# A change to a kernel

A Trainium2 kernel in Tile for eight cores. Each change is traced through the code before it is run; then its result is given, and at the end why.

## The inputs

From the reference program:

~~~python
D_MODEL = 2048
BATCH = 1
SEQ = 256
DEPTH = 2
N_A = DEPTH // 2
N_B = DEPTH - N_A
DIFF_HEADS = 16
DIFF_HEAD_DIM = D_MODEL // DIFF_HEADS // 2
DIFF_V_DIM = 2 * DIFF_HEAD_DIM
SB_HEADS = 16
SB_HEAD_DIM = D_MODEL // SB_HEADS
D_FF = -(-8 * D_MODEL // (3 * 256)) * 256
N_BUCKETS = 32
MAX_DISTANCE = 128
Q_BLOCK = 128
RMS_EPS = 1e-5
kernel_name = "yoco_diff_stickbreaking_trunk"
_drawn_inputs = setup_float32
def setup_float32(seed: int = 0) -> dict:
    key = jax.random.key(0)
    ks = jax.random.split(key, 20)
    D, F = D_MODEL, D_FF
    f32 = jnp.float32
    def w(k, shape, fan_in):
        return jax.random.normal(k, shape, f32) * (fan_in ** -0.5)
    def gain(k, shape):
        return 1.0 + 0.02 * jax.random.normal(k, shape, f32)
    return {
        "x": jax.random.normal(ks[0], (BATCH, SEQ, D), f32),
        "rel_bias": 0.5 * jax.random.normal(ks[1], (N_BUCKETS, DIFF_HEADS), f32),
        "attn_norm_g": gain(ks[2], (DEPTH, D)),
        "ffn_norm_g": gain(ks[3], (DEPTH, D)),
        "diff_w_qkv": w(ks[4], (N_A, D, 3 * D), D),
        "diff_w_o": w(ks[5], (N_A, D, D), D),
        "diff_lambda_q1": 0.1 * jax.random.normal(ks[6], (N_A, DIFF_HEAD_DIM), f32),
        "diff_lambda_k1": 0.1 * jax.random.normal(ks[7], (N_A, DIFF_HEAD_DIM), f32),
        "diff_lambda_q2": 0.1 * jax.random.normal(ks[8], (N_A, DIFF_HEAD_DIM), f32),
        "diff_lambda_k2": 0.1 * jax.random.normal(ks[9], (N_A, DIFF_HEAD_DIM), f32),
        "diff_subln_g": gain(ks[10], (N_A, DIFF_V_DIM)),
        "kv_norm_g": gain(ks[11], (D,)),
        "sb_w_kv": w(ks[12], (D, 2 * D), D),
        "sb_w_q": w(ks[13], (N_B, D, D), D),
        "sb_w_o": w(ks[14], (N_B, D, D), D),
        "ffn_w_gate": w(ks[15], (DEPTH, D, F), D),
        "ffn_w_up": w(ks[16], (DEPTH, D, F), D),
        "ffn_w_down": w(ks[17], (DEPTH, F, D), F),
        "final_norm_g": gain(ks[18], (D,)),
    }
def setup_float32(seed=0):
    import zlib
    import numpy as np
    out = dict(_drawn_inputs(seed))
    spreads = {}
    factors = {'ffn_norm_g': 3.427,
     'diff_lambda_q1': 2.866,
     'diff_lambda_k2': 8.0,
     'diff_subln_g': 3.328,
     'kv_norm_g': 18.65,
     'final_norm_g': 8.072}
    for name, (base, spread) in spreads.items():
        noise = np.random.default_rng([zlib.crc32(name.encode()), seed]).standard_normal(out[name].shape)
        drawn = base * np.exp(spread * noise) if base else spread * noise
        out[name] = __import__('jax').numpy.asarray(drawn.astype(out[name].dtype))
    for name, factor in factors.items():
        out[name] = (out[name] * factor).astype(out[name].dtype)
    return out
def setup_inputs():
    return {k: jnp.asarray(v).astype(jnp.bfloat16) for k, v in setup_float32(0).items()}
~~~

## The kernel

This version passes the check below. Parts that the changes do not touch are left out, as marked.

~~~python
import math
import ml_dtypes
import numpy as np
import concourse.bass as bass
from concourse import mybir
AF = mybir.ActivationFunctionType
OP = mybir.AluOpType
AX = mybir.AxisListType
F32 = mybir.dt.float32
BF = mybir.dt.bfloat16
FH = mybir.dt.float16
ET = mybir.EngineType
MESH = ("core_a", "core_b", "hbm")
GROUPS = [list(range(8))]
EPS = 1e-5
SC = 2.0 ** -5
BIG = -1.0e30
N_BUCKETS = 32
MAX_DISTANCE = 128
def input_shard_spec():
    col3 = (None, None, MESH)
# ... lines 22 to 28 stand in the diff
        "sb_w_o": col3,
        "ffn_w_gate": col3,
        "ffn_w_up": col3,
        "ffn_w_down": col3,
# ... lines 33 to 54 left out
def kernel(tc, ins, outs):
    nc = tc.nc
    x = ins["x"]
    out = outs[0]
    pid = nc.sync.partition_id()
    tabs = np.zeros((128, 3, 128), np.float32)
    tabs[:, 0, :] = np.eye(128)
    tabs[:, 1, :] = np.eye(128)[::-1]
    qi = np.arange(128)
    tabs[:, 2, :] = np.where(qi[None, :] < qi[:, None], 0.0, BIG)
# ... lines 65 to 71 stand in the diff
        if len(prev_dma) >= n:
            tc.add_manual_dep(
                d.ins,
                prev_dma[-n].ins.name,
                mybir.DependencyInfo(mybir.DependencyClass.Sync, mybir.DependencyReason.DATA),
                reason="bounded prefetch",
            )
        prev_dma.append(d)
        return d
    with (
        tc.tile_pool(name="const", bufs=1) as cp,
        tc.tile_pool(name="weights", bufs=1) as wp,
        tc.tile_pool(name="gather", bufs=1) as gp,
        tc.tile_pool(name="work", bufs=2) as kp,
        tc.tile_pool(name="dram", bufs=1, space=bass.MemoryType.DRAM) as dp,
        tc.tile_pool(name="psum", bufs=1, space=bass.MemoryType.PSUM) as pp,
        tc.manual_schedule(engines={ET.PE, ET.SP, ET.DVE, ET.Activation, ET.Pool}),
    ):
        og = [gp.tile([128, 8, 256], FH, name=f"og{t}") for t in range(2)]
# ... lines 91 to 119 stand in the diff
        bias_b = cp.tile([33, 384], BF, name="bias_b")
        nc.scalar.dma_start(out=bias_b[:], in_=bias_d[:])
# ... lines 122 to 212 stand in the diff
        for t in range(2):
            nc.gpsimd.memset(asx[t][:], 0.0)
        kT = cp.tile([128, 2, 256], FH, name="kT")
        vN = [cp.tile([128, 256], FH, name=f"vN{t}") for t in range(2)]
# ... lines 217 to 223 stand in the diff
            return pp.tile([128, 512], F32, name="mm", tag="mm", bufs=3)
        def tpt(dt, n):
            return pp.tile([128, n], dt, name="tp", tag="tp", bufs=2)
        def sct():
            return pp.tile([128, 512], F32, name="sc", tag="sc", bufs=2)
        def avt():
            return pp.tile([128, 256], F32, name="av", tag="av", bufs=1)
        def setup_small():
            ps = tpt(BF, 32)
# ... lines 233 to 254 stand in the diff
            nc.gpsimd.tensor_tensor(lp[:, 1, :], lamv[:, 2, :], lamv[:, 3, :], op=OP.mult)
            ls = cp.tile([128, 2], F32, name="ls")
            for i in range(2):
                nc.scalar.activation(lp[:, i, :], lp[:, i, :], AF.Copy, accum_out=ls[:, i:i + 1])
            le = cp.tile([128, 2], F32, name="le")
            nc.scalar.activation(le[:], ls[:], AF.Exp)
            lam_init = 0.8 - 0.6 * math.exp(-0.3 * 0)
            nc.gpsimd.tensor_tensor(nlam[:], le[:, 1:2], le[:, 0:1], op=OP.subtract)
            nc.gpsimd.tensor_scalar(nlam[:], nlam[:], -lam_init, None, op0=OP.add)
        def rsqrt(ss, eps, name, n=1):
            r = kp.tile([128, n], F32, name=f"r{name}", tag=f"r{name}")
            if eps is not None:
                nc.gpsimd.tensor_scalar(ss, ss, eps, None, op0=OP.add)
            nc.gpsimd.tensor_tensor(r[:], ss, mhalf[:, 0:n], op=OP.pow)
            return r
        def bcast(r, name):
            ps = tpt(F32, 128)
            nc.tensor.matmul(ps[:], lhsT=r[:, 0:1].to_broadcast([128, 128]), rhs=identf, start=True, stop=True)
            rbc = kp.tile([128, 128], F32, name=f"rbc{name}", tag="rbc", bufs=4)
            nc.scalar.copy(rbc[:], ps[:])
            return rbc
        def bc2(ap, n):
            return ap.unsqueeze(1).to_broadcast([ap.shape[0], n, ap.shape[1]])
        def pair(ap):
            return ap.rearrange("p (a b) -> p a b", a=2)
        class Link:
            def __init__(self, cc):
                self.cc, self.n = cc, 0
            def send(self, dst, src, pat="R p f -> S p R f"):
                sem = self.cc.sems[self.n]
                self.n += 1
                inc = self.cc.remote_dma_broadcast_einops(dst, src, remote_sem=sem, repeat=pat)
                self.cc.wait_inc(sem, inc, acquire=[dst])
        link = [None]
        def send(*a):
            link[0].send(*a)
        def proj_T(w, rhs_of, ps):
            for m in range(2):
                for j in range(16):
                    nc.tensor.matmul(
                        ps[:, m * 128:(m + 1) * 128],
                        lhsT=w[:, j, m * 128:(m + 1) * 128],
                        rhs=rhs_of(j),
                        start=j == 0,
                        stop=j == 15,
                    )
        def proj_N(w, lhs_of, ps):
            for j in range(16):
                nc.tensor.matmul(ps[:, 0:256], lhsT=lhs_of(j), rhs=w[:, j, :], start=j == 0, stop=j == 15)
        rx, rxb = [None, None], [None, None]
# ... lines 305 to 325 stand in the diff
            rx[t] = rsqrt(s1[:], None, f"x{t}")
        def resid():
            for t in range(2):
# ... lines 329 to 335 stand in the diff
            rxb[t] = bcast(rx[t], f"x{t}")
            nc.vector.tensor_tensor(
                kT[:, :, t * 128:(t + 1) * 128], pair(ps[:, 0:256]), bc2(rxb[t][:], 2), op=OP.mult
            )
        def q0(t):
            ps = mmt()
            proj_T(wqkv0[0], lambda j: xT[:, j, t * 128:(t + 1) * 128], ps)
            for s in range(2):
                P = slice(64 * s, 64 * s + 64)
                nc.vector.scalar_tensor_tensor(
                    qz[P, t, :, s, :], pair(ps[P, 0:256]), 0.125, bc2(rxb[t][P, :], 2), op0=OP.mult, op1=OP.mult
                )
        def v0(t):
            ps = mmt()
            proj_N(wqkv0[2], lambda j: xT[:, j, t * 128:(t + 1) * 128], ps)
            nc.scalar.activation(vN[t][:], ps[:, 0:256], AF.Copy, scale=rx[t][:])
        a_sb = [[None, None], [None, None]]
        pend = {}
        def scores0_a(t):
            n = 128 * (t + 1)
            vs, es = [], []
            for m in range(2):
                ps = sct()
                v = ps[:].rearrange("p (s k) -> p s k", s=2)[:, :, 0:n]
                vs.append(v)
                for s in range(2):
# ... lines 362 to 369 stand in the diff
                    nc.scalar.activation(
                        e[:, s, 0:n], v[:, s, :], AF.Exp, bias=nmx[:, s:s + 1], accum_out=sm[:, s:s + 1]
                    )
                es.append((e, sm))
# ... lines 374 to 390 stand in the diff
            for kb in range(t + 1):
                nc.tensor.transpose(
                    ps[:, kb * 128:(kb + 1) * 128], a_sb[t][m][:, kb * 128:(kb + 1) * 128], identh
                )
            nc.scalar.copy(aT[:, 0:t + 1, :], ps[:, 0:128 * (t + 1)].rearrange("p (a b) -> p a b", b=128))
            return aT
        def av0_a(t):
            aTs = [transpose_a(t, m) for m in range(2)]
            ps = avt()
            ss = kp.tile([128, 2], F32, name="sso")
            junk = kp.tile([128, 2, 128], BF, name="junko")
            for m in range(2):
                M = slice(m * 128, (m + 1) * 128)
                for kb in range(t + 1):
                    nc.tensor.matmul(
# ... lines 406 to 434 stand in the diff
            return sq
        def send_stat(t, i, sq):
            st = tpt(F32, 4)
            for c in range(2):
                nc.tensor.matmul(st[:, 0:1], lhsT=sq[:, c, :], rhs=onesb[:], start=c == 0, stop=c == 1)
            sm = kp.tile([128, 1], F32, name="stat", tag="stat", bufs=3)
            nc.scalar.copy(sm[:], st[:, 0:1])
            send(stats[t][:, i, :], sm[:], "R p o -> S p (R o)")
        def recv_r(hs, name):
            ss = kp.tile([128, 1], F32, name="ssr")
            j8 = kp.tile([128, 8], F32, name="j8")
            nc.scalar.activation(j8[:], hs, AF.Copy, bias=EPS / 8192.0, accum_out=ss[:])
# ... lines 447 to 470 stand in the diff
                        ps[:, i * 128:(i + 1) * 128], lhsT=sl[:, j], rhs=hcol(hg[t], j), start=j == 0, stop=j == 15
                    )
                if i in hooks:
                    hooks[i]()
                if pb == 0 and i == 2:
                    st["rbc"] = bcast(recv_r(stats[t][:, si, :], f"f{t}"), f"f{t}")
            rbc = st["rbc"]
            p3 = ps[:].rearrange("p (s b) -> p s b", b=128)
            def swiglu(items):
                v = []
                for g, u, dst, P, n, tg in items:
                    z = kp.tile([128, 2, 128], F32, name="z" + tg, tag="za")
                    th = kp.tile([128, 2, 128], F32, name="th" + tg, tag="tha")
                    uu = kp.tile([128, 2, 128], F32, name="uu" + tg, tag="uua")
                    v.append((z[0:P, 0:n, :], th[0:P, 0:n, :], uu[0:P, 0:n, :]))
                    nc.vector.tensor_tensor(v[-1][0], g, bc2(rbc[0:P, :], n), op=OP.mult)
                    nc.scalar.activation(v[-1][1], v[-1][0], AF.Tanh, scale=0.5)
                for (g, u, dst, P, n, tg), (zz, tt, uv) in zip(items, v):
                    ub = rbc[0:P, :] if P == 128 else rbc[64:128, :]
                    nc.vector.scalar_tensor_tensor(uv, u, 0.5 * SC, bc2(ub, n), op0=OP.mult, op1=OP.mult)
                for (g, u, dst, P, n, tg), (zz, tt, uv) in zip(items, v):
                    nc.vector.scalar_tensor_tensor(zz, tt, 1.0, zz, op0=OP.add, op1=OP.mult)
                for (g, u, dst, P, n, tg), (zz, tt, uv) in zip(items, v):
                    nc.vector.tensor_tensor(dst, zz, uv, op=OP.mult)
            pat = "R p i f -> S p R i f"
            if pb != 1:
                asend = kp.tile([128, 2, 128], FH, name="asend", tag="asend", bufs=2)
                swiglu([(p3[:, 0:2, :], p3[:, 2:4, :], asend[:], 128, 2, "a")])
                send(ag[t][pb][:], asend[:], pat)
            else:
# ... lines 501 to 503 left out
                    (p3[0:64, 2:3, :], p3[64:128, 2:3, :], asend[0:64, 1:2, :], 64, 1, "c"),
                ])
                send(ag[t][1][:], asend[:], pat)
# ... lines 507 to 524 stand in the diff
                        rhs=a,
                        start=k == 0,
                        stop=k == 43,
# ... lines 528 to 563 stand in the diff
            oms = []
            for m in range(2):
                ps = sct()
                nc.tensor.matmul(
                    ps[:, 0:n], lhsT=qT1[:, m, t * 128:(t + 1) * 128], rhs=kT1[:, m, 0:n], start=True, stop=False
                )
                nc.tensor.matmul(ps[:, n - 128:n], lhsT=identb, rhs=maskb, start=False, stop=True)
                om = kp.tile([128, 256], F32, name="om", tag="esm")
                nc.scalar.activation(om[:, 0:n], ps[:, 0:n], AF.Sigmoid, scale=-1.0)
                oms.append(om)
            for m in range(2):
                om = oms[m]
                cum = kp.tile([128, 257], F32, name="cum")
                nc.gpsimd.memset(cum[:, n:n + 1], 1.0)
                nc.vector.tensor_tensor_scan(
                    cum[:, 0:n][:, ::-1], om[:, 0:n][:, ::-1], zer[:, 0:n], 1.0, op0=OP.mult, op1=OP.add
                )
                a = kp.tile([128, 256], FH, name="a_sb", tag="a_sb", bufs=4)
                nc.vector.tensor_tensor(a[:, 0:n], cum[:, 1:n + 1], cum[:, 0:n], op=OP.subtract)
                a_sb[t][m] = a
        def av1(t):
            aTs = [transpose_a(t, m) for m in range(2)]
            ps = avt()
            for m in range(2):
                M = slice(m * 128, (m + 1) * 128)
                for kb in range(t + 1):
                    nc.tensor.matmul(
# ... lines 591 to 619 stand in the diff
            for i in range(2):
                R = slice(4 * i, 4 * i + 4)
                nc.vector.tensor_scalar_mul(of[:, R, :], fg[t][:, R, 0:128].bitcast(FH), r[:])
                nc.sync.dma_start(
# ... lines 624 to 704 stand in the diff
~~~

## The check

Each version is built for the chip and then run in the instruction-level simulator with its race detector on. The run must end, and the outputs must be finite and agree with the reference within bounds. A version can fail by a data race, a semaphore race, a deadlock, NaN or inf, wrong values, a read of memory that it has not written, or a refusal by the build. The simulator fills memory that was never written with NaN and refuses most reads of bytes that still belong to an earlier tile. Tile gives a tile its slot at its first write; tiles of one tag take their slots in the order in which the code first writes them, while other ready work may be reordered; a deadlock over slots is found when the kernel is built.

## Change 1, to the kernel above

~~~diff
--- before.py
+++ after.py
@@ -22,7 +22,6 @@
     return {
         "rel_bias": (None, MESH),
         "ffn_norm_g": (None, MESH),
-        "kv_norm_g": (MESH,),
         "final_norm_g": (MESH,),
         "diff_w_o": col3,
         "sb_w_q": col3,
@@ -65,7 +64,7 @@
     tabs_d = nc.inline_tensor(tabs.astype(ml_dtypes.bfloat16), name="tabs")
     bias_d = nc.inline_tensor(_bias_table().astype(ml_dtypes.bfloat16), name="bias_onehot")
     prev_dma = []
-    depth = [3]
+    depth = [4]
     def wload(dst, src):
         d = nc.sync.dma_start(out=dst, in_=src)
         n = depth[0]
@@ -91,29 +90,28 @@
         hg = [gp.tile([128, 8, 128], F32, name=f"hg{t}") for t in range(2)]
         stats = [gp.tile([128, 3, 8], F32, name=f"stats{t}") for t in range(2)]
         ag = [[gp.tile([128, 8, n, 128], FH, name=f"ag{i}{t}") for i, n in enumerate((2, 2, 2))] for t in range(2)]
-        kq = [gp.tile([128, 2, 8, 128], F32, name=f"kq{t}") for t in range(2)]
-        kvg = [kq[t][:, 0] for t in range(2)]
-        qg = [kq[t][:, 1] for t in range(2)]
-        flat = [kq[t][:].rearrange("p a r f -> p (a r f)") for t in range(2)]
-        fg = [flat[t][:, 0:1032].rearrange("p (r f) -> p r f", r=8) for t in range(2)]
+        fg = [gp.tile([128, 8, 129], F32, name=f"fg{t}") for t in range(2)]
+        kvg = [fg[t][:, :, 0:128] for t in range(2)]
         early = wp.tile([128, 5, 2048], BF, name="early", tag="wd")
         xn = [early[:, t] for t in range(2)]
         xT = early[:, 2:4].rearrange("p a n -> p (a n)").bitcast(FH).rearrange("p (j n) -> p j n", j=16)
         junk = early[:, 4]
-        shared = [b[:] for t in range(2) for b in (og[t], hg[t], stats[t], *ag[t], kq[t])]
+        shared = [b[:] for t in range(2) for b in (og[t], hg[t], stats[t], *ag[t], fg[t])]
         def load_xn(t):
             for hf in range(2):
                 C = slice(hf * 1024, hf * 1024 + 1024)
                 wload(xn[t][:, C], x[0, t * 128:(t + 1) * 128, C])
-        load_xn(0)
         tabs_b = cp.tile([128, 3, 128], BF, name="tabs_b")
         nc.scalar.dma_start(out=tabs_b[:], in_=tabs_d[:])
+        load_xn(0)
         grow = cp.tile([32, 128], BF, name="grow")
-        grow2 = cp.tile([32, 128], BF, name="grow2")
+        grow2 = cp.tile([64, 128], BF, name="grow2")
         rb = cp.tile([33, 2], BF, name="rb")
+        warm = cp.tile([128, 128], BF, name="warm")
+        nc.vector.memset(warm[:], 1.0)
         nc.vector.memset(rb[:], 1.0)
         nc.vector.memset(grow[:], 0.0)
-        nc.vector.memset(grow2[:], 0.0)
+        nc.gpsimd.memset(grow2[:], 0.0)
         ag_ = ins["attn_norm_g"]
         fg_ = ins["ffn_norm_g"]
         nc.scalar.dma_start(out=grow[0:16, :], in_=ag_[0].rearrange("(a b) -> a b", b=128))
@@ -122,91 +120,81 @@
         nc.scalar.dma_start(out=rb[0:32, :], in_=ins["rel_bias"][:, :])
         w_qkv = ins["diff_w_qkv"][0].rearrange("(j p) n -> p j n", p=128)
         wqkv0 = [wp.tile([128, 16, 256], BF, name=f"wqkv0_{i}") for i in range(3)]
+        def load_cols(w, src, off, n):
+            st = 16 // n
+            for q in range(n):
+                js = slice(q * st, (q + 1) * st)
+                wload(w[:, js, :], src[:, js, off])
         def load_qkv(i):
-            for hf in range(2):
-                js = slice(hf * 8, hf * 8 + 8)
-                wload(wqkv0[i][:, js, :], w_qkv[:, js, bass.ds(pid * 256 + 2048 * i, 256)])
+            load_cols(wqkv0[i], w_qkv, bass.ds(pid * 256 + 2048 * i, 256), 2)
         xs = cp.tile([128, 2, 256], BF, name="xs")
+        lamv = cp.tile([128, 4, 64], BF, name="lamv")
+        gfin = cp.tile([128, 256], BF, name="gfin")
         load_qkv(1)
-        load_xn(1)
         load_qkv(0)
         load_qkv(2)
-        nc.sync.dma_start(
-            out=xs[:],
-            in_=x[0].rearrange("(t p) n -> p t n", p=128)[:, :, bass.ds(pid * 256, 256)],
-        )
-        nc.sync.dma_start(
-            out=grow2[8:10, :],
-            in_=ag_[1:2, bass.ds(pid * 256, 256)].rearrange("o (a b) -> (o a) b", b=128),
-        )
-        lamv = cp.tile([128, 4, 64], BF, name="lamv")
-        gfin = cp.tile([128, 256], BF, name="gfin")
+        load_xn(1)
+        wload(xs[:], x[0].rearrange("(t p) n -> p t n", p=128)[:, :, bass.ds(pid * 256, 256)])
         for i, n in enumerate(("q1", "k1", "q2", "k2")):
             nc.gpsimd.dma_start(out=lamv[:, i, :], in_=ins[f"diff_lambda_{n}"][:, :].to_broadcast([128, 64]))
         def late_loads():
-            nc.gpsimd.dma_start(out=grow2[0:2, :], in_=fg_[0].rearrange("(a b) -> a b", b=128))
-            nc.gpsimd.dma_start(out=grow2[2:4, :], in_=fg_[1].rearrange("(a b) -> a b", b=128))
-            nc.gpsimd.dma_start(out=grow2[4:6, :], in_=ins["kv_norm_g"][:].rearrange("(a b) -> a b", b=128))
-            nc.gpsimd.dma_start(out=grow2[6:7, :], in_=ins["diff_subln_g"][:, :])
+            rows = lambda ap: ap.rearrange("(a b) -> a b", b=128)
+            nc.gpsimd.dma_start(out=grow2[0:2, :], in_=rows(fg_[0]))
+            nc.gpsimd.dma_start(out=grow2[2:4, :], in_=rows(fg_[1]))
+            nc.gpsimd.dma_start(out=grow2[4:5, :], in_=ins["diff_subln_g"][:, :])
+            nc.gpsimd.dma_start(out=grow2[5:21, :], in_=rows(ins["kv_norm_g"][:]))
+            nc.gpsimd.dma_start(out=grow2[21:37, :], in_=rows(ag_[1]))
             nc.gpsimd.dma_start(
                 out=gfin[:], in_=ins["final_norm_g"][:].rearrange("(a b) -> a b", a=1).to_broadcast([128, 256])
             )
+        full = slice(0, 256)
         def load_o(src, name, tag):
             w = wp.tile([128, 16, 256], BF, name=name, tag=tag)
-            s = src[0].rearrange("(j p) n -> p j n", p=128)
-            for hf in range(2):
-                js = slice(hf * 8, hf * 8 + 8)
-                wload(w[:, js, :], s[:, js, :])
+            load_cols(w, src[0].rearrange("(j p) n -> p j n", p=128), full, 4)
             return w
+        wg1 = wp.tile([128, 16, 768], BF, name="wg1")
+        wg2 = wp.tile([128, 16, 640], BF, name="wg2")
         def load_gu(layer):
             g = ins["ffn_w_gate"][layer].rearrange("(j p) n -> p j n", p=128)
             u = ins["ffn_w_up"][layer].rearrange("(j p) n -> p j n", p=128)
-            ws = []
-            for nm, lo, hi, nq in (("a", 0, 384, 4), ("m", 640, 704, 1), ("b", 384, 640, 2)):
-                w = wp.tile([128, 16, 2, hi - lo], BF, name=f"wgu{nm}{layer}", tag=f"wgu{nm}")
-                for q in range(nq):
-                    js = slice(q * 16 // nq, (q + 1) * 16 // nq)
-                    wload(w[:, js, 0, :], g[:, js, lo:hi])
-                    wload(w[:, js, 1, :], u[:, js, lo:hi])
-                ws.append(w)
-            return ws
+            for w, d0, src, lo, hi, n in (
+                (wg1, 0, g, 0, 320, 4),
+                (wg2, 0, u, 0, 256, 4),
+                (wg2, 256, g, 320, 704, 8),
+                (wg1, 320, u, 256, 704, 8),
+            ):
+                load_cols(w[:, :, d0:d0 + hi - lo], src, slice(lo, hi), n)
         def load_down(layer):
-            w = wp.tile([128, 8, 5, 256], BF, name=f"wd{layer}", tag="wd")
-            wx = wp.tile([128, 4, 256], BF, name=f"wdx{layer}", tag="wdx")
             d = ins["ffn_w_down"][layer].rearrange("(r f) n -> r f n", r=8)
             for r in range(8):
-                wload(w[:, r], d[r, 0:640, :].rearrange("(i p) n -> p i n", p=128))
+                wload(wd[:, r, 0:2], d[r, 0:256, :].rearrange("(i p) n -> p i n", p=128))
+                wload(wd[:, r, 2:5], d[r, 320:704, :].rearrange("(i p) n -> p i n", p=128))
             dx = ins["ffn_w_down"][layer].rearrange("(s e f) n -> e f s n", e=2, f=704)
             for e in range(2):
-                wload(wx[e * 64:(e + 1) * 64], dx[e, 640:704])
-            return w, wx
+                wload(wdx[e * 64:(e + 1) * 64], dx[e, 256:320])
         wo0 = load_o(ins["diff_w_o"], "wo0", "wo0")
-        wgu0 = load_gu(0)
-        depth[0] = 2
+        load_gu(0)
         def load_l1():
             w_kv = ins["sb_w_kv"][:, :].rearrange("(j p) n -> p j n", p=128)
             wk1 = wp.tile([128, 16, 256], BF, name="wk1", tag="wqkv0_1")
             wv1 = wp.tile([128, 16, 256], BF, name="wv1", tag="wqkv0_2")
-            wk = lambda w, off: [
-                wload(w[:, 8 * hf:8 * hf + 8, :], w_kv[:, 8 * hf:8 * hf + 8, bass.ds(pid * 256 + off, 256)])
-                for hf in range(2)
-            ]
-            wk(wk1, 0)
+            load_cols(wk1, w_kv, bass.ds(pid * 256, 256), 4)
             wq1 = load_o(ins["sb_w_q"], "wq1", "wqkv0_0")
-            wk(wv1, 2048)
+            load_cols(wv1, w_kv, bass.ds(pid * 256 + 2048, 256), 4)
             return wk1, wv1, wq1
         identb, flipb, maskb = tabs_b[:, 0, :], tabs_b[:, 1, :], tabs_b[:, 2, :]
         identf_t = cp.tile([128, 128], F32, name="identf")
         identf = identf_t[:]
+        idsc = cp.tile([128, 128], F32, name="idsc")
         identh_t = cp.tile([128, 128], FH, name="identh")
         identh = identh_t[:]
         onesb = cp.tile([128, 1], BF, name="onesb")
         nc.vector.memset(onesb[:], 1.0)
-        mhalf = cp.tile([128, 2], F32, name="mhalf")
+        mhalf = cp.tile([128, 4], F32, name="mhalf")
         nc.vector.memset(mhalf[:], -0.5)
         zer = cp.tile([128, 256], F32, name="zer")
         nc.gpsimd.memset(zer[:], 0.0)
-        resT = cp.tile([128, 2, 256], F32, name="resT")
+        hv, sq, rgs = [None, None], [None, None], [None, None]
         qz = cp.tile([128, 2, 2, 2, 128], FH, name="qz")
         nc.gpsimd.memset(qz[:], 0.0)
         asx = [cp.tile([128, 2, 128], FH, name=f"asx{t}") for t in range(2)]
@@ -217,7 +205,7 @@
         kT1 = cp.tile([128, 2, 256], FH, name="kT1")
         qT1 = cp.tile([128, 2, 256], FH, name="qT1")
         vN1 = [cp.tile([128, 256], FH, name=f"vN1{t}") for t in range(2)]
-        gcol = cp.tile([128, 32], F32, name="gcol")
+        gcol = cp.tile([128, 64], F32, name="gcol")
         hank = cp.tile([128, 2, 256], BF, name="hank")
         nlam = cp.tile([128, 1], F32, name="nlam")
         def mmt():
@@ -233,22 +221,26 @@
             nc.tensor.transpose(ps[:], grow[:], identb[0:32, 0:32])
             nc.vector.tensor_scalar_mul(gcol[:, 0:16], ps[:, 0:16], SC)
         def setup_g2():
-            ps = tpt(BF, 32)
-            nc.tensor.transpose(ps[:], grow2[:], identb[0:32, 0:32])
-            nc.vector.tensor_scalar_mul(gcol[:, 16:26], ps[:, 0:10], SC)
-            nc.vector.tensor_scalar_mul(gcol[:, 22:23], gcol[:, 22:23], 0.8 / SC)
-        scr = dp.tile([2, 384], BF, name="scr")
+            ps = tpt(BF, 64)
+            nc.tensor.transpose(ps[:], grow2[:], identb[0:64, 0:64])
+            nc.scalar.activation(gcol[:, 16:20], ps[:, 0:4], AF.Copy, scale=SC)
+            nc.scalar.activation(gcol[:, 20:21], ps[:, 4:5], AF.Copy, scale=0.8)
+            nc.scalar.copy(gcol[:, 21:53], ps[:, 5:37])
         def setup_bias():
             ps = mmt()
             nc.tensor.matmul(ps[0:2, 0:384], lhsT=rb[:], rhs=bias_b[:], start=True, stop=True)
             cb = cp.tile([2, 384], BF, name="cb")
             nc.vector.tensor_copy(cb[:], ps[0:2, 0:384])
+            scr = dp.tile([2, 384], BF, name="scr")
             nc.gpsimd.dma_start(out=scr[:], in_=cb[:])
-        def setup_hank():
             for m in range(2):
                 row = scr[m:m + 1, 0:256]
                 src = bass.AP(tensor=row.tensor, offset=row.offset, ap=[[1, 128], [1, 256]])
                 nc.gpsimd.dma_start(out=hank[:, m, :], in_=src)
+        def warmup(n):
+            ps = sct()
+            for _ in range(n):
+                nc.tensor.matmul(ps[:, 0:128], lhsT=warm[:], rhs=warm[:], start=True, stop=True)
         def setup_lam():
             lp = cp.tile([128, 2, 64], F32, name="lp")
             nc.gpsimd.tensor_tensor(lp[:, 0, :], lamv[:, 0, :], lamv[:, 1, :], op=OP.mult)
@@ -305,21 +297,34 @@
         def xpose(t):
             T = slice(t * 128, (t + 1) * 128)
             ss = kp.tile([128, 2], F32, name="ssx")
-            for hf in range(2):
-                C = slice(hf * 1024, hf * 1024 + 1024)
-                nc.scalar.activation(
-                    junk[:, C], xn[t][:, C], AF.Square, scale=2048.0 ** -0.5 / 32.0, accum_out=ss[:, hf:hf + 1]
-                )
+            sc = 2048.0 ** -0.5 / 32.0
+            if t == 0:
+                for hf in range(2):
+                    C = slice(hf * 1024, hf * 1024 + 1024)
+                    nc.scalar.activation(junk[:, C], xn[t][:, C], AF.Square, scale=sc, accum_out=ss[:, hf:hf + 1])
             for q in range(4):
                 ps = tpt(BF, 512)
                 for i in range(4):
                     j = q * 4 + i
                     nc.tensor.transpose(ps[:, i * 128:(i + 1) * 128], xn[t][:, j * 128:(j + 1) * 128], identb)
-                nc.vector.tensor_tensor(
-                    xT[:, q * 4:q * 4 + 4, T],
-                    ps[:].rearrange("p (a b) -> p a b", a=4),
-                    gcol[:, q * 4:q * 4 + 4].unsqueeze(2).to_broadcast([128, 4, 128]),
-                    op=OP.mult,
+                if t == 0 or q % 2 == 0:
+                    nc.vector.tensor_tensor(
+                        xT[:, q * 4:q * 4 + 4, T],
+                        ps[:].rearrange("p (a b) -> p a b", a=4),
+                        gcol[:, q * 4:q * 4 + 4].unsqueeze(2).to_broadcast([128, 4, 128]),
+                        op=OP.mult,
+                    )
+                else:
+                    for i in range(4):
+                        j = q * 4 + i
+                        nc.scalar.activation(
+                            xT[:, j, T], ps[:, i * 128:(i + 1) * 128], AF.Copy, scale=gcol[:, j:j + 1]
+                        )
+            if t == 1:
+                nc.scalar.activation(junk[:, 0:1024], xn[t][:, 0:1024], AF.Square, scale=sc, accum_out=ss[:, 0:1])
+                nc.vector.tensor_tensor_reduce(
+                    junk[:, 1024:2048], xn[t][:, 1024:2048], xn[t][:, 1024:2048], sc * sc, 0.0,
+                    OP.mult, OP.add, ss[:, 1:2],
                 )
             s1 = kp.tile([128, 1], F32, name="ssx1")
             nc.gpsimd.tensor_scalar(s1[:], ss[:, 0:1], ss[:, 1:2], EPS / 1024.0, op0=OP.add, op1=OP.add)
@@ -329,7 +334,13 @@
                 ps = tpt(BF, 256)
                 for c in range(2):
                     nc.tensor.transpose(ps[:, c * 128:(c + 1) * 128], xs[:, t, c * 128:(c + 1) * 128], identb)
-                nc.scalar.copy(resT[:, :, t * 128:(t + 1) * 128], pair(ps[:]))
+                hv[t] = kp.tile([128, 2, 128], F32, name=f"hTx{t}", tag=f"hT{t}", bufs=2)
+                nc.scalar.copy(hv[t][:], pair(ps[:]))
+        def gained(t, g0):
+            rg = kp.tile([128, 2, 128], F32, name=f"rg{t}", tag=f"rg{t}", bufs=1)
+            for c in range(2):
+                nc.scalar.activation(rg[:, c, :], hv[t][:, c, :], AF.Copy, scale=gcol[:, g0 + c:g0 + c + 1])
+            rgs[t] = rg
         def k0(t):
             ps = mmt()
             proj_T(wqkv0[1], lambda j: xT[:, j, t * 128:(t + 1) * 128], ps)
@@ -362,8 +373,7 @@
                     nc.tensor.matmul(v[:, s, :], lhsT=flipb, rhs=hank[:, m, 256 - n:256], start=True, stop=False)
                     nc.tensor.matmul(v[:, s, :], lhsT=qz[:, t, m, s, :], rhs=kT[:, m, 0:n], start=False, stop=True)
                 nmx = kp.tile([128, 2], F32, name="nmx")
-                nc.vector.reduce_max(nmx[:], v, axis=AX.X)
-                nc.vector.tensor_scalar_mul(nmx[:], nmx[:], -1.0)
+                nc.vector.reduce_max(nmx[:], v, axis=AX.X, negate=True)
                 e = kp.tile([128, 2, 256], F32, name="esm")
                 sm = kp.tile([128, 2], F32, name="sm")
                 for s in range(2):
@@ -374,17 +384,23 @@
             pend["s", t] = es
         def scores0_b(t):
             n = 128 * (t + 1)
+            es = kp.tile([128, 2], F32, name="eps_s")
             for m in range(2):
                 e, sm = pend["s", t][m]
                 rs = kp.tile([128, 2], F32, name="rs")
-                nc.vector.reciprocal(rs[:], sm[:])
-                nc.vector.tensor_mul(rs[:, 1:2], rs[:, 1:2], nlam[:])
-                nc.vector.tensor_scalar_mul(e[:, 1, 0:n], e[:, 1, 0:n], rs[:, 1:2])
+                nc.vector.reciprocal(rs[:, 0:1], sm[:, 1:2])
+                nc.vector.scalar_tensor_tensor(
+                    rs[:, 1:2], rs[:, 0:1], sm[:, 0:1], nlam[:], op0=OP.mult, op1=OP.mult
+                )
                 a = kp.tile([128, 256], FH, name="a_sb", tag="a_sb", bufs=4)
                 nc.vector.scalar_tensor_tensor(
-                    a[:, 0:n], e[:, 0, 0:n], rs[:, 0:1], e[:, 1, 0:n], op0=OP.mult, op1=OP.add
+                    a[:, 0:n], e[:, 1, 0:n], rs[:, 1:2], e[:, 0, 0:n], op0=OP.mult, op1=OP.add
+                )
+                nc.gpsimd.tensor_scalar(
+                    es[:, m:m + 1], sm[:, 0:1], sm[:, 0:1], EPS, op0=OP.mult, op1=OP.mult
                 )
                 a_sb[t][m] = a
+            pend["e", t] = es
         def transpose_a(t, m):
             aT = kp.tile([128, 2, 128], FH, name="aT", tag="aT", bufs=3)
             ps = tpt(FH, 256)
@@ -406,29 +422,19 @@
                         ps[:, M], lhsT=aTs[m][:, kb, :], rhs=vN[kb][:, M], start=kb == 0, stop=kb == t
                     )
                 nc.scalar.activation(junk[:, m, :], ps[:, M], AF.Square, scale=128.0 ** -0.5, accum_out=ss[:, m:m + 1])
-            r = rsqrt(ss[:], EPS, f"o{t}", n=2)
+            nc.gpsimd.tensor_tensor(ss[:], ss[:], pend["e", t][:], op=OP.add)
+            pend["o", t] = (ps, rsqrt(ss[:], None, f"o{t}", n=2))
+        def av0_b(t):
+            ps, r = pend["o", t]
             on = kp.tile([128, 256], FH, name="on")
+            pt = tpt(FH, 256)
             for m in range(2):
                 M = slice(m * 128, (m + 1) * 128)
                 nc.vector.tensor_scalar_mul(on[:, M], ps[:, M], r[:, m:m + 1])
-            pend["o", t] = on
-        def av0_b(t):
-            on = pend["o", t]
-            pt = tpt(FH, 256)
-            for m in range(2):
-                M = slice(m * 128, (m + 1) * 128)
                 nc.tensor.transpose(pt[:, M], on[:, M], identh)
             osend = kp.tile([128, 256], FH, name="osend", tag="osend")
-            nc.vector.tensor_scalar_mul(osend[:], pt[:], gcol[:, 22:23])
+            nc.vector.tensor_scalar_mul(osend[:], pt[:], gcol[:, 20:21])
             send(og[t][:], osend[:])
-        def scale_h(hT, g0, name):
-            msg_w = kp.tile([128, 128], F32, name=f"msg{name}", tag=f"msg{name}")
-            msg = msg_w[:].bitcast(FH)
-            for c in range(2):
-                nc.vector.tensor_scalar_mul(
-                    msg[:, c * 128:(c + 1) * 128], hT[:, c, :], gcol[:, g0 + c:g0 + c + 1]
-                )
-            return msg_w
         def square_h(hT):
             sq = kp.tile([128, 2, 128], BF, name="sq")
             nc.scalar.activation(sq[:], hT[:], AF.Square, scale=2048.0 ** -0.5 / 32.0)
@@ -447,24 +453,31 @@
             return rsqrt(ss[:], None, name)
         def hcol(g, j):
             return g[:, j // 2, (j % 2) * 64:(j % 2) * 64 + 64].bitcast(FH)
-        def oproj(t, w, res, g0, name):
+        def new_msg(t):
+            m = kp.tile([128, 128], F32, name=f"msg{t}", tag=f"msg{t}")
+            return m, m[:].bitcast(FH)
+        def oproj(t, w, g0, name):
             ps = mmt()
             proj_T(w, lambda j: og[t][:, j // 2, (j % 2) * 128:(j % 2) * 128 + 128], ps)
+            mw, msg = new_msg(t)
+            for c in range(2):
+                C = slice(c * 128, (c + 1) * 128)
+                nc.vector.scalar_tensor_tensor(
+                    msg[:, C], ps[:, C], gcol[:, g0 + c:g0 + c + 1], rgs[t][:, c, :], op0=OP.mult, op1=OP.add
+                )
+            send(hg[t][:], mw[:])
             hT = kp.tile([128, 2, 128], F32, name=f"hT{name}", tag=f"hT{t}", bufs=2)
-            nc.vector.tensor_tensor(hT[:], pair(ps[:, 0:256]), res, op=OP.add)
-            msg = scale_h(hT, g0, "h")
-            sq = square_h(hT)
-            send(hg[t][:], msg[:])
-            return hT, sq
-        def ffn_in(t, si, ws, pb, st, hooks={}):
-            wa, wm, wb = ws
+            nc.vector.tensor_tensor(hT[:], pair(ps[:, 0:256]), hv[t][:], op=OP.add)
+            hv[t] = hT
+            sq[t] = square_h(hT)
+        def ffn_in(t, si, pb, st, hooks={}):
             ps = mmt()
             if pb == 0:
-                slots = [wa[:, :, gu, i * 128:(i + 1) * 128] for gu in range(2) for i in range(2)]
+                slots = [wg1[:, :, 0:128], wg1[:, :, 128:256], wg2[:, :, 0:128], wg2[:, :, 128:256]]
             elif pb == 1:
-                slots = [wa[:, :, 0, 256:384], wa[:, :, 1, 256:384], wm[:].rearrange("p j a b -> p j (a b)")]
+                slots = [wg2[:, :, 256:384], wg1[:, :, 384:512], wg1[:, :, 256:384]]
             else:
-                slots = [wb[:, :, gu, i * 128:(i + 1) * 128] for gu in range(2) for i in range(2)]
+                slots = [wg2[:, :, 384:512], wg2[:, :, 512:640], wg1[:, :, 512:640], wg1[:, :, 640:768]]
             for i, sl in enumerate(slots):
                 for j in range(16):
                     nc.tensor.matmul(
@@ -507,18 +520,22 @@
         def tail_shift(t):
             v = ag[t][1][:, :, 1, :].rearrange("p (s e) f -> p s e f", e=2)
             nc.vector.tensor_copy(v[64:128, :, 0, :], v[0:64, :, 1, :])
-        def act_tiles(t, w, wx):
+        def act_tiles(t):
             for pb, lst in ((0, (0, 1)), (1, (2,)), (2, (3, 4))):
                 for r in range(8):
                     for n, i in enumerate(lst):
-                        yield ag[t][pb][:, r, n, :], w[:, r, i, :]
+                        yield ag[t][pb][:, r, n, :], wd[:, r, i, :]
                 if pb == 1:
                     for s in range(4):
-                        yield ag[t][1][:, 2 * s, 1, :], wx[:, s, :]
-        def down_T(t, w, wx, hT, name, hook=None):
+                        yield ag[t][1][:, 2 * s, 1, :], wdx[:, s, :]
+        def scaled(t):
+            hs = kp.tile([128, 256], F32, name=f"hs{t}", tag=f"rg{t}", bufs=1)
+            nc.scalar.activation(hs[:], hv[t][:].rearrange("p a b -> p (a b)"), AF.Copy, scale=SC)
+            rgs[t] = hs
+        def down_T(t, name, hook=None):
             ps = mmt()
             for c in range(2):
-                for k, (a, ww) in enumerate(act_tiles(t, w, wx)):
+                for k, (a, ww) in enumerate(act_tiles(t)):
                     nc.tensor.matmul(
                         ps[:, c * 128:(c + 1) * 128],
                         lhsT=ww[:, c * 128:(c + 1) * 128],
@@ -528,36 +545,42 @@
                     )
                 if c == 0 and hook:
                     hook()
+            mw, msg = new_msg(t)
+            nc.vector.tensor_tensor(msg, ps[:, 0:256], rgs[t][:], op=OP.add)
+            send(kvg[t], mw[:])
             h2 = kp.tile([128, 2, 128], F32, name=f"hT{name}", tag=f"hT{t}", bufs=2)
             nc.vector.scalar_tensor_tensor(
-                h2[:], pair(ps[:, 0:256]), 1.0 / SC, hT[:], op0=OP.mult, op1=OP.add
+                h2[:], pair(ps[:, 0:256]), 1.0 / SC, hv[t][:], op0=OP.mult, op1=OP.add
             )
-            mk = scale_h(h2, 20, "h")
-            send(kvg[t], mk[:])
-            mq = scale_h(h2, 24, "q")
-            send(qg[t], mq[:])
-            return h2, square_h(h2)
+            hv[t] = h2
+            sq[t] = square_h(h2)
+        def gain_w(w, g0, js):
+            for j in js:
+                if j % 2:
+                    nc.vector.tensor_scalar_mul(w[:, j, :].bitcast(FH), w[:, j, :], gcol[:, g0 + j:g0 + j + 1])
+                else:
+                    nc.scalar.activation(
+                        w[:, j, :].bitcast(FH), w[:, j, :], AF.Copy, scale=gcol[:, g0 + j:g0 + j + 1]
+                    )
         st1 = [{}, {}]
-        def k1(t, hook=None):
+        def k1_mm(t):
+            st1[t]["k"] = mmt()
+            proj_T(wk1.bitcast(FH), lambda j: hcol(kvg[t], j), st1[t]["k"])
+        def q1_mm(t):
+            st1[t]["q"] = mmt()
+            proj_T(wq1.bitcast(FH), lambda j: hcol(kvg[t], j), st1[t]["q"])
+        def kq1_out(t):
             T = slice(t * 128, (t + 1) * 128)
-            ps = mmt()
-            proj_T(wk1, lambda j: hcol(kvg[t], j), ps)
-            if hook:
-                hook()
             r = recv_r(stats[t][:, 1, :], f"a{t}")
             st1[t]["r"] = r
-            st1[t]["rbc"] = bcast(r, f"a{t}")
-            nc.vector.tensor_tensor(kT1[:, :, T], pair(ps[:, 0:256]), bc2(st1[t]["rbc"][:], 2), op=OP.mult)
-        def q1(t):
-            T = slice(t * 128, (t + 1) * 128)
-            ps = mmt()
-            proj_T(wq1, lambda j: hcol(qg[t], j), ps)
+            rbc = bcast(r, f"a{t}")
+            nc.vector.tensor_tensor(kT1[:, :, T], pair(st1[t]["k"][:, 0:256]), bc2(rbc[:], 2), op=OP.mult)
             nc.vector.scalar_tensor_tensor(
-                qT1[:, :, T], pair(ps[:, 0:256]), 128 ** -0.5, bc2(st1[t]["rbc"][:], 2), op0=OP.mult, op1=OP.mult
+                qT1[:, :, T], pair(st1[t]["q"][:, 0:256]), 128 ** -0.5, bc2(rbc[:], 2), op0=OP.mult, op1=OP.mult
             )
         def v1(t):
             ps = mmt()
-            proj_N(wv1, lambda j: hcol(kvg[t], j), ps)
+            proj_N(wv1.bitcast(FH), lambda j: hcol(kvg[t], j), ps)
             nc.scalar.activation(vN1[t][:], ps[:, 0:256], AF.Copy, scale=st1[t]["r"][:])
         def scores1(t):
             n = 128 * (t + 1)
@@ -591,29 +614,24 @@
                         ps[:, M], lhsT=vN1[kb][:, M], rhs=aTs[m][:, kb, :], start=kb == 0, stop=kb == t
                     )
             osend = kp.tile([128, 256], FH, name="osend", tag="osend")
-            nc.vector.tensor_copy(osend[:], ps[:])
+            nc.scalar.copy(osend[:], ps[:])
             send(og[t][:], osend[:])
-        def h_natural(hT, name):
-            ps = tpt(F32, 256)
+        def down_final(t):
+            ps = mmt()
             for c in range(2):
-                nc.tensor.transpose(ps[:, c * 128:(c + 1) * 128], hT[:, c, :], identf)
-            hn = kp.tile([128, 256], F32, name="hnat")
-            nc.scalar.copy(hn[:], ps[:])
-            return hn
-        def down_final(t, w, wx, hn):
-            ps = mmt()
-            for k, (a, ww) in enumerate(act_tiles(t, w, wx)):
-                nc.tensor.matmul(ps[:, 0:256], lhsT=a, rhs=ww, start=k == 0, stop=k == 43)
-            h4 = kp.tile([128, 256], F32, name="h4", tag="za")
-            nc.vector.scalar_tensor_tensor(h4[:], ps[:, 0:256], 1.0 / SC, hn[:], op0=OP.mult, op1=OP.add)
+                nc.tensor.matmul(
+                    ps[:, c * 128:(c + 1) * 128], lhsT=hv[t][:, c, :], rhs=idsc[:], start=c == 0, stop=False
+                )
+            for k, (a, ww) in enumerate(act_tiles(t)):
+                nc.tensor.matmul(ps[:, 0:256], lhsT=a, rhs=ww, start=False, stop=k == 43)
             msg_w = kp.tile([128, 129], F32, name="msgf", tag="msgf")
             msg = msg_w[:].bitcast(FH)
             junk = kp.tile([128, 256], BF, name="junkf", tag="tha")
             nc.scalar.activation(
-                junk[:], h4[:], AF.Square, scale=2048.0 ** -0.5 / 32.0, accum_out=msg_w[:, 128:129]
+                junk[:], ps[:, 0:256], AF.Square, scale=2048.0 ** -0.5 / 32.0 / SC, accum_out=msg_w[:, 128:129]
             )
-            nc.vector.scalar_tensor_tensor(msg[:, 0:256], h4[:], SC, gfin[:], op0=OP.mult, op1=OP.mult)
-            send(fg[t], msg_w[:])
+            nc.vector.tensor_tensor(msg[:, 0:256], ps[:, 0:256], gfin[:], op=OP.mult)
+            send(fg[t][:], msg_w[:])
         def finish(t):
             r = recv_r(fg[t][:, :, 128:129].rearrange("p r o -> p (r o)"), f"z{t}")
             of = og[t][:].bitcast(BF)
@@ -624,81 +642,89 @@
                     out=out[0, t * 128:(t + 1) * 128, i * 1024:(i + 1) * 1024].rearrange("p (r f) -> p r f", r=4),
                     in_=of[:, R, :],
                 )
-        with tc.collective(replica_groups=GROUPS, shared_outs=shared, sems=32) as cc:
+        with tc.collective(replica_groups=GROUPS, shared_outs=shared, sems=30) as cc:
             link[0] = Link(cc)
-            hv, sq = [None, None], [None, None]
-            def res0(t):
-                return resT[:, :, t * 128:(t + 1) * 128]
+            warmup(26)
             setup_small()
             xpose(0)
             setup_bias()
-            nc.vector.tensor_copy(identf, identb)
-            nc.vector.tensor_copy(identh, identb)
+            nc.gpsimd.tensor_copy(identf, identb)
+            nc.gpsimd.tensor_copy(identh, identb)
+            nc.gpsimd.tensor_scalar(idsc[:], identb, SC, None, op0=OP.mult)
             k0(0)
-            setup_hank()
             late_loads()
-            xpose(1)
+            setup_lam()
             q0(0)
-            setup_lam()
             scores0_a(0)
             scores0_b(0)
             v0(0)
             av0_a(0)
-            k0(1)
+            xpose(1)
             setup_g2()
             av0_b(0)
+            k0(1)
             q0(1)
             resid()
+            gained(0, 16)
             scores0_a(1)
-            hv[0], sq[0] = oproj(0, wo0, res0(0), 16, "a1")
+            oproj(0, wo0, 16, "a1")
             scores0_b(1)
             v0(1)
-            wd0, wdx0 = load_down(0)
             wk1, wv1, wq1 = load_l1()
+            wd = wp.tile([128, 8, 5, 256], BF, name="wd", tag="wd")
+            wdx = wp.tile([128, 4, 256], BF, name="wdx")
+            load_down(0)
             send_stat(0, 0, sq[0])
+            gained(1, 16)
             av0_a(1)
             st = [{}, {}]
-            def oproj_mid(t, w, res, g0, name):
-                hv[t], sq[t] = oproj(t, w, res, g0, name)
-            ffn_in(0, 0, wgu0, 0, st[0], {0: lambda: av0_b(1)})
-            ffn_in(0, 0, wgu0, 1, st[0], {0: lambda: oproj_mid(1, wo0, res0(1), 16, "b1")})
+            ffn_in(0, 0, 0, st[0], {0: lambda: av0_b(1)})
+            ffn_in(0, 0, 1, st[0], {0: lambda: oproj(1, wo0, 16, "b1")})
             wo1 = load_o(ins["sb_w_o"], "wo1", "wo0")
             send_stat(1, 0, sq[1])
-            ffn_in(0, 0, wgu0, 2, st[0])
-            ffn_in(1, 0, wgu0, 0, st[1])
-            ffn_in(1, 0, wgu0, 1, st[1])
+            ffn_in(0, 0, 2, st[0])
+            scaled(0)
+            scaled(1)
+            ffn_in(1, 0, 0, st[1])
+            gain_w(wk1, 21, range(0, 16))
+            ffn_in(1, 0, 1, st[1])
             tail_shift(0)
-            ffn_in(1, 0, wgu0, 2, st[1])
-            wgu1 = load_gu(1)
-            hv[0], sq[0] = down_T(0, wd0, wdx0, hv[0], "a2")
+            gain_w(wq1, 37, range(0, 16))
+            ffn_in(1, 0, 2, st[1])
+            load_gu(1)
+            gain_w(wv1, 21, range(0, 16))
+            down_T(0, "a2")
             tail_shift(1)
-            hv[1], sq[1] = down_T(1, wd0, wdx0, hv[1], "b2", lambda: send_stat(0, 1, sq[0]))
-            wd1, wdx1 = load_down(1)
-            k1(0, lambda: send_stat(1, 1, sq[1]))
-            q1(0)
+            nc.scalar.activation(mhalf[:, 2:3], mhalf[:, 0:1], AF.Sigmoid)
+            down_T(1, "b2", lambda: send_stat(0, 1, sq[0]))
+            load_down(1)
+            gained(0, 18)
+            k1_mm(0)
+            send_stat(1, 1, sq[1])
+            q1_mm(0)
+            kq1_out(0)
+            v1(0)
             scores1(0)
-            v1(0)
+            k1_mm(1)
+            gained(1, 18)
             av1(0)
-            k1(1)
-            q1(1)
-            hv[0], sq[0] = oproj(0, wo1, hv[0][:], 18, "a3")
+            q1_mm(1)
+            kq1_out(1)
+            v1(1)
             scores1(1)
-            send_stat(0, 2, sq[0])
-            v1(1)
+            oproj(0, wo1, 18, "a3")
             av1(1)
             st = [{}, {}]
-            ffn_in(0, 2, wgu1, 0, st[0])
-            ffn_in(0, 2, wgu1, 1, st[0], {0: lambda: oproj_mid(1, wo1, hv[1][:], 18, "b3")})
+            ffn_in(0, 2, 0, st[0], {0: lambda: send_stat(0, 2, sq[0])})
+            ffn_in(0, 2, 1, st[0], {0: lambda: oproj(1, wo1, 18, "b3")})
             send_stat(1, 2, sq[1])
-            ffn_in(0, 2, wgu1, 2, st[0])
-            hn = [h_natural(hv[0], "a"), None]
-            ffn_in(1, 2, wgu1, 0, st[1])
-            ffn_in(1, 2, wgu1, 1, st[1])
+            ffn_in(0, 2, 2, st[0])
+            ffn_in(1, 2, 0, st[1])
+            ffn_in(1, 2, 1, st[1])
             tail_shift(0)
-            ffn_in(1, 2, wgu1, 2, st[1])
-            hn[1] = h_natural(hv[1], "b")
-            down_final(0, wd1, wdx1, hn[0])
+            ffn_in(1, 2, 2, st[1])
+            down_final(0)
             tail_shift(1)
-            down_final(1, wd1, wdx1, hn[1])
+            down_final(1)
             finish(0)
             finish(1)
~~~

### Trace

1. The hunks in order:
 - The `kv_norm_g` shard entry goes, so the full 2048 arrive. `depth` is 4 throughout.
 - `kq` becomes `fg` [128,8,129], with `kvg` a view of it and `qg` gone. `grow2` grows to 64 rows, and `warm` is new.
 - Loads go through `load_cols`. `wg1`/`wg2` replace the wgu tiles, and `wd`/`wdx` become single tiles. `gcol` has 64 columns, `mhalf` 4, `idsc` is new, `resT` goes.
 - `setup_g2` is re-indexed, hank is merged into `setup_bias`, and `warmup` takes a `sc` slot.
 - `xpose(1)` is split between ACT and DVE, with a `tensor_tensor_reduce`. `hv`, `gained` and `scaled` use tags hT{t} and rg{t}.
 - `scores0_b` leaves out a division, and `av0_a`/`av0_b` move the normalisation.
 - `oproj` and `down_T` send the message first. `gain_w` scales weights in place, and k1/q1 are split.
 - `down_final` adds the residual on PE. `sems` is 30 and the main order changes.

2. Semaphores: are 30 enough, at one per `send`? og takes 2+2, hg 2+2, stats 2×3=6, ag 2 layers×2×3=12, kvg 2, fg 2. The sum is 30. The old count had two `qg` sends more, 32, so the constant follows.

3. Gate/up layout. `wg1` holds g[0:320] at 0:320 and u[256:704] at 320:768. `wg2` holds u[0:256] at 0:256 and g[320:704] at 256:640.
 - pb 0: `wg1[0:256]`=g[0:256], `wg2[0:256]`=u[0:256].
 - pb 1: `wg2[256:384]`=g[320:448], `wg1[384:512]`=u[320:448], and `wg1[256:384]`=g[256:320]|u[256:320].
 - pb 2: `wg2[384:640]`=g[448:704], `wg1[512:768]`=u[448:704].

 `load_down` puts rows 0:256 in i=0,1, rows 320:704 in i=2..4 and rows 256:320 in `wdx`. Each activation block meets its own rows.

4. Gain columns. `grow2` rows: 0-3 ffn gains, 4 subln, 5-20 kv, 21-36 attn layer 1. `gcol[:,16:20]` is scaled by SC, column 20 by 0.8, and `gcol[:,21:53]` copies `ps[:,5:37]`, so kv is 21..36 and attn is 37..52. `gain_w(wk1,21)`, `(wq1,37)` and `(wv1,21)` match. Row j holds features j*128+p, as `w[:, j, :]` does, and `hcol` gives core j//2, half j%2, the same feature. Rows 37..63 hold the gpsimd memset. `av0_b` now reads column 20, written by `setup_g2` before it.

5. In-place `gain_w`: could a write overtake a read? Input and output are the same bytes element by element, both two bytes wide. In the two-port mode the Trainium skill's VectorE page warns of partial overlap between shifted operands; here the shift is zero. Values are about 0.022 times 18.65, well inside fp16. The matmuls read `wk1.bitcast(FH)`, the bytes just written. A bitcast on the tile itself rather than on a slice is new in the printed lines, and its support cannot be seen.

6. Message scale. `down_T` used `1.0 / SC` on `ps`, so `ps` is SC·down. `scaled` gives SC·h, and the sum is SC·h2. The statistic uses `2048.0 ** -0.5 / 32.0`, the same SC, so `r` cancels it. In `oproj`, ps·gcol + hv·gcol equals the old (ps+hv)·gcol.

7. `scores0_b`: a = e0 + e1·(sm0·nlam/sm1) is sm0 times the old value. The mean square grows by sm0², and `es` adds EPS·sm0² through `pend["e", t]` before the power, so `r` cancels sm0 exactly. `es` column m pairs with `ss` column m. Row sums reach at most 256, so fp16 `a` stays finite.

8. `down_final`: does the `c == 1` start=False matmul add onto stale data? The Trainium skill's PSUM page says a first matmul clears the bits of the whole 2 KiB bank over its quadrants. c=0 covers 128 partitions, so columns 128:256 have clear bits and c=1 overwrites. The 44 tiles then add to both halves. lhsT=hv (feature by token) and rhs=SC·identity give token by feature, SC·h, in fp32 on both sides as in `bcast`. The Square scale is divided by SC and msg drops its SC factor; both agree.

9. In the same place ACT squares `ps` while DVE multiplies `ps`: two engines read one bank, which the PSUM page calls a collision, reads included. Tile orders any same-bank pair of engines within a tensor, and both name the same `mm` tile, so the pair is serialized.

10. Does a fast core's final send into `fg[t]` hit a slow core still reading `kvg[t]`? `down_final` needs layer-1 ag from every core. A slow core sends it only after its ffn matmuls, which stand behind `v1(1)` on PE, and matmuls complete in program order. The same chain covers og (av1 needs kvg from all), hg, and ag, whose layer-0 readers in `down_T` precede the sender's layer-1 statistics and hg.

11. Slots.
 - mm (3): k, q and v for t=0, then k, q and v for t=1; each reuse follows `kq1_out` or the `vN1` copy in code.
 - av (1): `av0_b(0)` reads before `av0_a(1)` writes.
 - rg{t} (1): `gained`, `oproj`, `scaled`, `down_T`, `gained` alternate writer and last reader.
 - hT{t} (2): hTa2 reuses hTx0's slot after `oproj` has read it.
 - `wd` takes `early`'s slot after `v0(1)`, the last reader of `xT`, earlier in code.
 - The SP queue then waits on earlier work: wo1 on `oproj(1)`, `load_gu(1)` on `ffn_in(1, 0, 2)`. No cycle forms.

12. Space: the wgu tiles were 24576+4096+16384=45056 bytes, and `wg1`+`wg2` are 24576+20480=45056. kq to fg frees about 8 KB and resT 2 KB; rg replaces hnat. The total shrinks.

13. First reads and small operands. `warm` is memset before `warmup`, and its PSUM result is never read. `mhalf[:, 2:3]` is overwritten by the Sigmoid, but `rsqrt` reads only columns 0:2. `nlam` comes from `setup_lam`, before `scores0_b(0)`. The hank read stays within scr: 127+255=382 of 384, each row 384 long. Stats for layer 1, t=0 are sent in hook 0, before the receive at i == 2. The gpsimd copies to identf, identh and idsc touch SBUF only.

14. `tensor_tensor_reduce` with `sc * sc` gives the sum of x²·sc² into `ss[:, 1:2]`, the ACT half's scale, with in0 and in1 in one quadrant. The Trainium skill does not say how the builder treats this call, nor `negate=True`; nothing printed contradicts either.

15. Forecast: layout, scales, semaphore count and slot order all close. The riskiest new access is the shared-bank accumulation in `down_final`, closed by `start=c == 0` clearing the whole bank and by same-bank ordering of its two readers. What remains is builder acceptance of the few new call forms. A pass is expected.

Verdict before the run: it passes the check (chance of passing: 80 in 100).

### Result

The version passed the check.

## Why change 1 passed

A near version read memory that it had not written, or went out of bounds:

~~~text
concourse.bass_interp.WorkerFailure: Worker process crashed during simulation: 1 (exit code 1), 2 (exit code 1), 3 (exit code 1), 4 (exit code 1), 5 (exit code 1), 6 (exit code 1), 7 (exit code 1), 8 (exit code 1)
Worker 1 raised RuntimeError: Attempt to read data for sbuf tensor gcol_218 (id: 52) accessed memory that's uninitialized
(The other workers' errors are in this exception's `raised`, and on stderr.)
~~~

From that version to this one:

~~~diff
--- before.py
+++ after.py
@@ -621,5 +621,5 @@
             for c in range(2):
                 nc.tensor.matmul(
-                    ps[:, c * 128:(c + 1) * 128], lhsT=hv[t][:, c, :], rhs=idsc[:], start=True, stop=False
+                    ps[:, c * 128:(c + 1) * 128], lhsT=hv[t][:, c, :], rhs=idsc[:], start=c == 0, stop=False
                 )
             for k, (a, ww) in enumerate(act_tiles(t)):
@@ -661,7 +661,7 @@
             av0_a(0)
             xpose(1)
+            setup_g2()
             av0_b(0)
             k0(1)
-            setup_g2()
             q0(1)
             resid()
~~~

The change moves the sub-layer-norm gain to column 20 of `gcol`. `setup_g2` writes it with `nc.scalar.activation(gcol[:, 20:21], ps[:, 4:5], AF.Copy, scale=0.8)`, and `av0_b` reads it in `nc.vector.tensor_scalar_mul(osend[:], pt[:], gcol[:, 20:21])`. `setup_small` fills only `gcol[:, 0:16]`, so nothing else writes column 20.

In this version the main order is `xpose(1)`, `setup_g2()`, `av0_b(0)`, so the write is traced before the read and Tile orders the pair as a read after a write. The near version called `setup_g2()` after `k0(1)`, behind `av0_b(0)`. The read then had no earlier writer to depend on, and the run stopped on `gcol_218` as uninitialized memory. The message names the tensor, not the instruction; the printed code settles it as the read in `av0_b(0)`, since every other `gcol` read stands behind the writer of its columns in both versions.

The deciding rule comes from the code's order together with the message: bytes of a tile that a VectorE instruction reads, as `av0_b` does here, need a writer earlier in the code than their first reader.

The near version also had `start=True` for both column blocks in `down_final`. By the PSUM skill page the second would clear the first block's bits, so later matmuls would overwrite its residual; no run shown reached that.

The trace in hindsight. The forecast was right. Step 4 decided it: column 20 is "written by `setup_g2` before it", which is the line the near version lacked. Step 8 closed the other repaired place, `start=c == 0`. Step 15 named that accumulation as the riskiest access, while the near run failed first on `gcol`.

Recounted and holding: 30 sends; `gcol` columns 16 to 52; 45056 bytes for the gate/up weights before and after; hank's last element 382 of 384.

Steps 5 and 14 left builder acceptance of `wk1.bitcast(FH)`, `tensor_tensor_reduce` and `negate=True` as guesses; the pass settles them for the build and the simulator, not on a chip.

To carry over. When a change moves a constant to another column of a shared tile and reorders the setup calls, find the call that writes that column and check that it stands before the first reader in the main sequence.
